# A change to a kernel

A Trainium2 kernel in Tile for eight cores. Each change is traced through the code before it is run; then its result is given, and at the end why.

## The inputs

From the reference program:

~~~python
D_MODEL = 1024
BATCH = 1
SEQ = 256
DEPTH = 2
CTX_LEN = 256
GRID_W = 64
N_MOD = 9
D_FF = 2816
NORM_EPS = 1e-6
RWKV_HEAD = 64
D_RWKV = 3 * D_MODEL // 4
RWKV_HEADS = D_RWKV // RWKV_HEAD
DECAY_RANK = 64
ICLR_RANK = 64
GATE_RANK = 128
DECAY_SCALE = 0.606531
GN_EPS = 64e-5
D_FOURIER = D_MODEL // 4
FOURIER_GROUPS = 4
FOURIER_GROUP = D_FOURIER // FOURIER_GROUPS
D_A_IN = 3 * D_RWKV + DECAY_RANK + ICLR_RANK + GATE_RANK
D_EVEN_IN = D_A_IN + D_FOURIER
D_MIX_EVEN = D_RWKV + D_FOURIER
D_CONV = 3 * D_MODEL // 4
CONV_WIDTH = 31
POOL_WIDTHS = (2, 4, 8, 16)
D_POOL = D_MODEL // 4
POOL_GROUP = D_POOL // len(POOL_WIDTHS)
D_ODD_IN = 2 * D_CONV + D_POOL
D_MIX_ODD = D_CONV + D_POOL
kernel_name = 'hybrid_rwkv7_fnet_conformer_pool_dit'
~~~

The reference program's inputs, by name, type and shape, before any split over the cores:

~~~text
x: bfloat16 [1, 256, 1024]
c: bfloat16 [1, 1024]
ctx: bfloat16 [1, 256, 1024]
c_ctx: bfloat16 [1024]
ada_w: bfloat16 [2, 1024, 9216]
ada_b: bfloat16 [2, 9216]
norm_g: bfloat16 [2, 3, 1024]
ffn1_w_gu: bfloat16 [2, 1024, 5632]
ffn1_w_down: bfloat16 [2, 2816, 1024]
ffn2_w_gu: bfloat16 [2, 1024, 5632]
ffn2_w_down: bfloat16 [2, 2816, 1024]
e_w_in: bfloat16 [1, 1024, 2816]
e_mu: bfloat16 [1, 2560]
e_w0: bfloat16 [1, 2, 768]
e_w_up: bfloat16 [1, 2, 64, 768]
e_a0: bfloat16 [1, 2, 768]
e_a_up: bfloat16 [1, 2, 64, 768]
e_g_up: bfloat16 [1, 128, 768]
e_k_k: bfloat16 [1, 768]
e_k_a: bfloat16 [1, 768]
e_r_k: bfloat16 [1, 768]
e_gn_w: bfloat16 [1, 768]
e_gn_b: bfloat16 [1, 768]
e_w_out: bfloat16 [1, 1024, 1024]
o_w_in: bfloat16 [1, 1024, 1792]
o_conv_w: bfloat16 [1, 31, 768]
o_conv_b: bfloat16 [1, 768]
o_cnorm_g: bfloat16 [1, 768]
o_pool_w: bfloat16 [1, 4, 64, 64]
o_pool_scale: bfloat16 [1, 256]
o_w_out: bfloat16 [1, 1024, 1024]
final_g: bfloat16 [1024]
~~~

## The kernel

This version passes the check below. Parts that the changes do not touch are left out, as marked.

~~~python
import numpy as np
import ml_dtypes
import concourse.bass as bass
from concourse import mybir
AX = ("core_a", "core_b", "hbm")
G8 = [list(range(8))]
BF = mybir.dt.bfloat16
F32 = mybir.dt.float32
U16 = mybir.dt.uint16
ALU = mybir.AluOpType
ACT = mybir.ActivationFunctionType
MUL, ADD, SUB, MAX = ALU.mult, ALU.add, ALU.subtract, ALU.max
# ... lines 13 to 25 left out
def _consts():
    p = np.arange(128)
    s, t = p[:, None], p[None, :]
    same = (s // 64) == (t // 64)
    cols, off = [], {}
    def put(name, a):
        off[name] = sum(c.shape[1] for c in cols)
        cols.append(np.asarray(a, np.float32).reshape(128, -1))
    put("ident", np.eye(128))
    put("ones", np.ones((128, 128)))
    put("zero", np.zeros((128, 128)))
# ... lines 37 to 52 left out
    cc, sc = np.cos(ang) / 128.0, -np.sin(ang) / 128.0
    put("fc", np.concatenate([np.block([[cc, z], [z, cc]]), np.block([[sc, z], [z, sc]])], 1))
    n = np.arange(256)
    at = 2 * np.pi * np.outer(n, n) / 256.0
    for tt in range(2):
        put("ct%d" % tt, np.cos(at)[tt * 128:(tt + 1) * 128])
        put("st%d" % tt, np.sin(at)[tt * 128:(tt + 1) * 128])
    return np.concatenate(cols, 1).astype(ml_dtypes.bfloat16), off
def _pool_table():
    out = np.zeros((4, 128, 512), np.float32)
    n = 256
    for gi, w in enumerate((2, 4, 8, 16)):
        m = np.zeros((n, n))
        for t in range(n):
            lo, hi = max(t - w // 2, 0), min(t + (w - 1 - w // 2), n - 1)
            m[lo:hi + 1, t] += 1.0 / (hi - lo + 1)
            m[t, t] -= 1.0
        out[gi] = m.reshape(2, 128, n).transpose(1, 0, 2).reshape(128, 512)
    return out.astype(ml_dtypes.bfloat16)
def _core_table():
    out = np.zeros((8, 128, 2), np.float32)
    out[:6, :, 0] = 1.0
    out[6:, :, 1] = 1.0
    return out
def kernel(tc, ins, outs):
    nc = tc.nc
    V, S, PE, GP = nc.vector, nc.scalar, nc.tensor, nc.gpsimd
    carr, coff = _consts()
    cdram = nc.inline_tensor(carr, name="kconst")
    pdram = nc.inline_tensor(_pool_table(), name="kpool")
    mdram = nc.inline_tensor(_core_table(), name="kcore")
    with tc.tile_pool(name="sb", bufs=1) as sb, \
            tc.tile_pool(name="wk", bufs=2) as wk, \
            tc.tile_pool(name="pm", bufs=4, space=bass.MemoryType.PSUM) as pm, \
# ... lines 87 to 111 stand in the diff
            return pm.tile([128, 512], F32, name="mm_%d" % cnt[0], tag="mm")
        def AU():
            cnt[0] += 1
            return px.tile([128, 512], F32, name="au_%d" % cnt[0], tag="au")
        pid = nc.sync.partition_id()
        hc = pid % 6
        pid_a = nc.scalar.partition_id()
        last = {}
        def D(out, in_, after=None):
            i = nc.sync.dma_start(out=out, in_=in_)
            for a in ([] if after is None else [after]):
                tc.add_manual_dep(i.ins, a.ins.name,
                                  mybir.DependencyInfo(mybir.DependencyClass.Sync, mybir.DependencyReason.DATA),
                                  reason="bulk load behind an exchange")
            return i
        cst = T([128, carr.shape[1]], BF, "cst")
        def C(name, n=128):
            return cst[:, coff[name]:coff[name] + n]
        c8 = T([128, 2, 8], BF, "c8")
        vb = T([128, 80], BF, "vb")
        S.dma_start(out=vb[:, 0:18], in_=ins["ada_b"].rearrange("l (j c) -> c (l j)", c=1024)[bass.ds(pid_a * 128, 128), :], allow_slow_non_contiguous=True)
        S.dma_start(out=vb[:, 18:24], in_=ins["norm_g"].rearrange("l n p -> p (l n)"), allow_slow_non_contiguous=True)
        S.dma_start(out=c8[:, 0, :], in_=ins["c"][0, :].rearrange("(p k) -> p k", p=128))
        S.dma_start(out=c8[:, 1, :], in_=ins["c_ctx"][:].rearrange("(p k) -> p k", p=128))
        S.dma_start(out=cst[:, 0:256], in_=cdram[:, 0:256])
        V.memset(vb[:, 24:80], 0.0)
        NV = 80
        vf = T([128, NV], F32, "vf")
        vcol = {}
        nv = [0]
        def vec(eng, name, src, n=1, p0=0, p1=128, after=None):
            vcol[name] = nv[0]
            i = eng.dma_start(out=vb[p0:p1, nv[0]:nv[0] + n], in_=src, allow_slow_non_contiguous=True)
            if after is not None:
# ... lines 146 to 151 left out
        def vv(name, i=0):
            return vf[:, vcol[name] + i:vcol[name] + i + 1]
        vcol["ab0"], vcol["ab1"], vcol["ng"] = 0, 9, 18
        nv[0] = 24
        V.tensor_copy(vf[:, 0:24], vb[:, 0:24])
        ada = {}
        def load_ada(l, js, after=None):
            for j in js:
                ada[l, j] = W([128, 8, 128], BF, "ada", 5)
                D(ada[l, j][:], ins["ada_w"][l, :, bass.ds(j * 1024 + pid * 128, 128)].rearrange("(p k) c -> p k c", p=128), after)
        load_ada(0, (1,))
        xt = [W([128, 2, 128], BF, "xt", 2) for _ in range(2)]
        D(xt[1][:], ins["ctx"][0].rearrange("(q p) c -> p q c", p=128))
        load_ada(0, (0,))
        D(xt[0][:], ins["x"][0].rearrange("(q p) c -> p q c", p=128))
        def load_gu(name, l, after=None, w=None, qs=(0, 1)):
            if w is None:
# ... lines 169 to 173 left out
        def load_dn(name, l, after=None):
# ... lines 175 to 183 left out
        GP.memset(pw[:], 0.0)
        pbm = T([128, 2, 256], BF, "pbm")
        mx = tc.alloc_tile_pool(name="mx", bufs=1)
        ewp = tc.alloc_tile_pool(name="ewp", bufs=1)
        ew = ewp.tile([128, 8, 768], BF, name="ew")
        wuw = mx.tile([128, 2, 128], BF, name="wuw")
        wua = mx.tile([128, 2, 128], BF, name="wua")
        gup = mx.tile([128, 128], BF, name="gup")
        ewo = mx.tile([128, 8, 128], BF, name="ewo")
        xww = mx.tile([128, 2, 256], BF, name="xww")
        GP.memset(wuw[:], 0.0)
        GP.memset(wua[:], 0.0)
        GP.memset(xww[:], 1.0)
        ewin = ins["e_w_in"][0]
        def load_ew(i, o, after=None):
            D(ew[:, :, 128 * i:128 * (i + 1)], ewin[:, bass.ds(o, 128)].rearrange("(k p) c -> p k c", p=128), after)
        def loads_b(after):
            D(cst[:, 256:], cdram[:, 256:], after)
            load_ada(0, (4, 3), after)
# ... lines 203 to 217 left out
        def loads_c(after):
# ... lines 219 to 227 left out
            vec(Q, "cw", ins["o_conv_w"][0].rearrange("w c -> c w"), 31, 0, 96, after=after)
# ... lines 229 to 233 left out
        GP.memset(nhalf[:], -0.5)
# ... lines 235 to 243 left out
        def order(inst, after):
            tc.add_manual_dep(inst.ins, after.ins.name,
                              mybir.DependencyInfo(mybir.DependencyClass.NoSync, mybir.DependencyReason.DATA),
                              reason="issue order")
        def do_mod(l, j, after=None):
            ps = AU()
            for k in range(8):
                m = PE.matmul(ps[:, 0:2], lhsT=ada[l, j][:, k, :], rhs=csil[:, k, :], start=(k == 0), stop=(k == 7))
                if after is not None:
                    order(m, after)
# ... lines 254 to 261 left out
        for s in (1, 0):
            ps = AU()
            for q in range(2):
                PE.matmul(ps[:, q * 128:(q + 1) * 128], lhsT=xt[s][:, q, :], rhs=C("ident"), start=True, stop=True)
# ... lines 266 to 272 left out
        def stats(src, dst, np_=128, eps=1024e-6 / 8):
            sq = W([128, 256], BF, "sq")
            nt = src.shape[-1]
            if np_ < 128:
                V.memset(sq[:], 0.0)
            S.activation(sq[0:np_, 0:nt], src, ACT.Square)
            ps = AU()
            nq = nt // 128
            for q in range(nq):
                PE.matmul(ps[:, q:q + 1], lhsT=sq[:, q * 128:(q + 1) * 128], rhs=C("ones", 1), start=True, stop=True)
            return V.tensor_scalar(dst, ps[:, 0:nq], eps, None, op0=ADD)
        def allgather(pay, w, stream):
            if w == 256:
                ag = W([128, 8, 262], BF, "ag262", 2)[:, :, 0:256]
            else:
                ag = W([128, 8, w], BF, "ag%d" % w, {262: 2, 132: 3, 130: 2}.get(w, 1))[:]
            with tc.collective(replica_groups=G8, shared_outs=[ag], sems=1, stream=stream) as cc:
                inc = cc.remote_dma_broadcast_einops(ag.bitcast(U16), pay[:].bitcast(U16), remote_sem=cc.sems[0], repeat="R p f -> S p R f")
                last["trig"] = cc.last_trigger
                cc.wait_inc(cc.sems[0], inc, acquire=[ag])
            return ag
        def alltoall(src, stream, nt, after=None):
# ... lines 295 to 298 left out
            with tc.collective(replica_groups=G8, shared_outs=[ag], sems=1, stream=stream) as cc:
                inc = cc.remote_dma_broadcast_einops(ag, src[:], remote_sem=cc.sems[0], rearrange="R p S f -> S p R f")
                last["trig"] = cc.last_trigger
                if after is not None:
                    order(cc.last_trigger, after)
                cc.wait_inc(cc.sems[0], inc, acquire=[ag])
            return ag
        def norm_send(s, l, n):
# ... lines 307 to 313 left out
            last["pay%d" % s] = stats(src, pay[:, nt + 2:w].bitcast(F32))
            return allgather(pay, w, "s%d" % s)
        def rstd_tok(st):
            nq = st.shape[-1]
            red = W([128, 2], F32, "red")
            V.reduce_sum(red[:, 0:nq], st.rearrange("p r t -> p t r"), axis=mybir.AxisListType.X)
            rs = W([128, 2], F32, "rs")
            GP.tensor_tensor(rs[:, 0:nq], red[:, 0:nq], nhalf[:, 0:nq], op=ALU.pow)
            return rs
        def rstd_bcast(st, nch):
            nq = st.shape[-1]
# ... lines 325 to 329 left out
            for q in range(nq):
                for e in range(2):
                    PE.matmul(ps[:, q * 128:(q + 1) * 128], lhsT=hl[:, e, q:q + 1].to_broadcast([128, 128]), rhs=C("ident"),
# ... lines 333 to 337 left out
        def ffn(s, l, n, gu, dn, hn, tanh=False, ag=None, mods=(), after=None, bbs=None, own=True):
            nt, ms = NT[s], int(s == 1)
            if ag is None:
# ... lines 341 to 344 left out
            for i, (m0, mn) in enumerate(MT):
# ... lines 346 to 349 left out
                for q, ps, o in ((0, pg, 0), (1, pu, uo)):
                    for k in range(8):
                        last["gu%d" % s] = PE.matmul(ps[0:mn, o:o + nw], lhsT=gu[:, k, q * 352 + m0:q * 352 + m0 + mn], rhs=ag[:, k, 0:nw],
# ... lines 353 to 356 left out
                if rb is None:
                    rb = rstd_bcast(ag[:, :, nt + 2:].bitcast(F32), 1024)
                for i_, mn_, pg_, pu_, uo_ in ev:
                    if own:
                        bb = W([128, 2], F32, "bb", 8)
                        bbs.append(bb)
                        V.tensor_scalar(bb[0:mn_, 0:1], pg_[0:mn_, nt:nt + 1], 0.5 if tanh else 1.0, None, op0=MUL)
                        V.tensor_copy(bb[0:mn_, 1:2], pu_[0:mn_, uo_ + nt:uo_ + nt + 1])
                    bb = bbs[i_]
                    g = W([128, 256], F32, "g", 2)[0:mn_, 0:nt]
                    u = W([128, 256], F32, "u", 2)[0:mn_, 0:nt]
                    sg = W([128, 256], F32, "sg", 2)[0:mn_, 0:nt]
                    V.tensor_tensor(g, pg_[0:mn_, 0:nt], rb[0:mn_, 0:nt], op=MUL)
                    V.tensor_tensor(u, pu_[0:mn_, uo_:uo_ + nt], rb[0:mn_, 0:nt], op=MUL)
                    if tanh:
                        S.activation(sg, g, ACT.Tanh, scale=0.5, bias=bb[0:mn_, 0:1])
                        gb = W([128, 256], F32, "gb", 1)[0:mn_, 0:nt]
                        S.activation(gb, g, ACT.Identity, scale=0.5, bias=bb[0:mn_, 0:1])
                        gu_ = W([128, 256], F32, "g", 2)[0:mn_, 0:nt]
                        V.scalar_tensor_tensor(gu_, u, bb[0:mn_, 1:2], gb, op0=ADD, op1=MUL)
                        V.scalar_tensor_tensor(act[0:mn_, i_, :], sg, 1.0, gu_, op0=ADD, op1=MUL)
                    else:
                        S.activation(sg, g, ACT.Silu, bias=bb[0:mn_, 0:1])
                        V.scalar_tensor_tensor(act[0:mn_, i_, :], u, bb[0:mn_, 1:2], sg, op0=ADD, op1=MUL)
                ev = []
            for j in mods:
                do_mod(l, j)
            yield
            snd = W([128, 8, nt], BF, "snd%d" % nt, 1 if nt == 256 else 2)
            per = 512 // nt
            nb = 8 // per
            for m2 in range(nb):
                ps = MM()
                for e in range(per):
                    m = m2 * per + e
                    for i, (m0, mn) in enumerate(MT):
                        last["dn%d" % s] = PE.matmul(ps[:, e * nt:(e + 1) * nt], lhsT=dn[0:mn, i, m * 128:(m + 1) * 128],
                                                     rhs=act[0:mn, i, :], start=(i == 0), stop=(i == 2))
                dst = snd[:, m2 * per:m2 * per + per, :].rearrange("p a b -> p (a b)")
# ... lines 396 to 402 stand in the diff
            yield
            ps = AU()
            for k in range(8):
                PE.matmul(ps[:, 0:nt], lhsT=C("ident"), rhs=rc[:, k, :], start=(k == 0), stop=(k == 7))
            o = hn[:] if s < 2 else hn[:, (s - 2) * 128:(s - 1) * 128]
            V.scalar_tensor_tensor(o, ps[:, 0:nt], gate[:, l, n, ms:ms + 1], hcur[s], op0=MUL, op1=ADD)
            hcur[s] = o
            yield
        PEQ = {mybir.EngineType.PE}
        def step(g, k=1):
            for _ in range(k):
                next(g)
        def send(s, l, n):
            pays[s] = norm_send(s, l, n)
        def set_halves():
            hcur[2], hcur[3] = h[0][:, 0:128], h[0][:, 128:256]
        def ffn_chain(stages, mods=(), hook=None, fill=lambda: None):
            set_halves()
            gens = []
            hn = None
            for l, n, gu, dn in stages:
                hn = W([128, 256], F32, "h0", 3)
                bbs = []
                gens.append((ffn(2, l, n, gu, dn, hn, bbs=bbs), ffn(3, l, n, gu, dn, hn, bbs=bbs, own=False)))
            for s in (2, 3):
                send(s, *stages[0][0:2])
            step(gens[0][0])
            for i, (a, b) in enumerate(gens):
                nxt = i + 1 < len(gens)
                step(a, 2)
# ... lines 433 to 445 left out
                step(b)
                if nxt:
                    send(3, *stages[i + 1][0:2])
                    fill()
                    if hook is not None:
                        hook(last["pay3"])
            h[0] = hn
        def outproj(pay, w, gcol, s, l):
            ag = allgather(pay, 256, "s%d" % s)
            ps = AU()
            for k in range(8):
                PE.matmul(ps[:, 0:256], lhsT=w[:, k, :], rhs=ag[:, k, :], start=(k == 0), stop=(k == 7))
            hn = W([128, 256], F32, "h%d" % s, 3 - s)
            V.scalar_tensor_tensor(hn[:], ps[:, 0:256], gcol, h[s][:], op0=MUL, op1=ADD)
            h[s] = hn
        half_ka = T([128, 4], F32, "half_ka")
        ha0 = T([128, 2], F32, "ha0")
        mus = T([128, 5, 2], F32, "mus")
        rkb = T([128, 128], BF, "rkb")
        def mixer_consts():
            order(V.tensor_copy(hm[:], C("hm", 2)), last["snd1"])
            order(V.tensor_copy(vf[:, 24:36], vb[:, 24:36]), last["snd1"])
            V.tensor_scalar(half_ka[:, 0:1], vv("e_k_a"), 0.5, None, op0=MUL)
            V.tensor_scalar(half_ka[:, 1:2], vv("e_k_a"), -0.5, 1.0, op0=MUL, op1=ADD)
            V.tensor_scalar(ha0[:], vf[:, vcol["a0"]:vcol["a0"] + 2], 0.5, None, op0=MUL)
            m5 = vf[:, vcol["mu_r"]:vcol["mu_r"] + 5]
            V.tensor_scalar(mus[:, :, 0], m5, -1.0, 1.0, op0=MUL, op1=ADD)
            V.tensor_scalar(mus[:, :, 1], m5, 0.5, None, op0=MUL)
            V.tensor_scalar(rkb[:], C("blk"), vv("e_r_k"), None, op0=MUL)
        def proj(ag, rb, w0, mi):
# ... lines 476 to 495 stand in the diff
            return z
        def rsq_heads(sq, scale, lo, tag):
            ps = AU()
            for q in range(2):
                PE.matmul(ps[:, 2 * q:2 * q + 2], lhsT=sq[:, q * 128:(q + 1) * 128], rhs=C("hm", 2), start=True, stop=True)
            t = W([128, 4], F32, tag + "a", 2)
            V.tensor_scalar(t[:], ps[:, 0:4], scale, lo, op0=MUL, op1=(MAX if scale == 1.0 else ADD))
            t2 = W([128, 4], F32, tag + "b", 2)
            GP.tensor_tensor(t2[:], t[:], nhalf[:], op=ALU.pow)
            wx = W([128, 4, 64], BF, tag + "w", 2)
            V.tensor_copy(wx[:], t2[:].unsqueeze(2).to_broadcast([128, 4, 64]))
            po = AU()
# ... lines 508 to 526 stand in the diff
                    o = pcs[:, d * 256 + q * 128:d * 256 + q * 128 + 128]
                    PE.matmul(o, lhsT=thw[:, q, d, :], rhs=C("mi%d" % d), start=True, stop=False)
                    PE.matmul(o, lhsT=C("ones"), rhs=C("mi%d" % d), start=False, stop=True)
            LS = -0.3032655
            we = T([128, 2, 4, 66], BF, "we")
            GP.memset(we[:], 1.0)
# ... lines 533 to 572 stand in the diff
            qx = T([128, 2, 256], BF, "qx")
# ... lines 574 to 583 stand in the diff
                return a.rearrange("p h (c t) -> p h c t", t=64)
            for d in range(2):
                ex = we[:, d, :, 0:64] if d == 0 else we[:, d, :, 1:65]
                ic = we[:, d, :, 1:65] if d == 0 else we[:, d, :, 0:64]
                for hh in range(2):
                    V.tensor_tensor(pr[:, d, hh, :].rearrange("p (c t) -> p c t", t=64), kke[:, hh, :].rearrange("p (c t) -> p c t", t=64), ex, op=MUL)
# ... lines 590 to 599 stand in the diff
                def later():
                    sgt = W([128, 256], BF, "sgt", 1)
                    S.activation(sgt[:], gd[:], ACT.Tanh, scale=0.5)
                    sgb = W([128, 256], BF, "sgb", 1)
                    V.tensor_scalar(sgb[:], sgt[:], 0.5, 0.5, op0=MUL, op1=ADD)
                    ps = AU()
                    PE.matmul(ps[:, 0:256], lhsT=gup[:], rhs=sgb[:], start=True, stop=True)
                    gg = W([128, 256], F32, "gg", 1)
                    V.tensor_scalar(gg[:], ps[:, 0:256], cm[:, 0:1], None, op0=MUL)
                    ps = AU()
                    PE.matmul(ps[:, 0:256], lhsT=rkb[:], rhs=xx[:], start=True, stop=True)
                    bon = W([128, 256], F32, "bon", 1)
                    V.tensor_tensor(bon[:], ps[:, 0:256], v[:], op=MUL)
                    b1 = W([128, 256], F32, "b1", 1)
                    V.scalar_tensor_tensor(b1[:], bon[:], vv("e_gn_b"), gg[:], op0=ADD, op1=MUL)
                    fb = fourier(fu)
                    bg = W([128, 256], F32, "bg", 1)
                    V.scalar_tensor_tensor(bg[:], fb[:, 0:256], cm[:, 1:2], b1[:], op0=MUL, op1=ADD)
                    gw = W([128, 256], F32, "gw", 1)
# ... lines 619 to 635 stand in the diff
                mk = C("ms%d" % d).unsqueeze(1).to_broadcast([128, 2, 128])
            def bc(m, n):
                return m.unsqueeze(1).to_broadcast([128, n, 128])
            def mv(a):
                return a.rearrange("p (a h) t -> p a h t", a=2) if lat else a
            for b in range(2):
                sl = slice(b * 128, (b + 1) * 128)
                pq, pk = MM(), MM()
                PE.matmul(pq[:, 0:ncol], lhsT=qx[:, d, sl], rhs=pr[:, d, :, sl], start=True, stop=True)
                PE.matmul(pk[:, 0:ncol], lhsT=kx[:, d, sl], rhs=pr[:, d, :, sl], start=True, stop=True)
                V.tensor_tensor(mv(aq[:, b]), mv(pq[:, 0:ncol].rearrange("p (g t) -> p g t", t=128)), mk, op=MUL)
                V.tensor_tensor(mv(ak[:, b]), mv(pk[:, 0:ncol].rearrange("p (g t) -> p g t", t=128)), mk, op=MUL)
                ps = MM()
                PE.matmul(ps[:, 0:128], lhsT=kx[:, d, sl], rhs=C("ident"), start=True, stop=True)
                PE.matmul(ps[:, 128:256], lhsT=qx[:, d, sl], rhs=C("ident"), start=True, stop=True)
                PE.matmul(ps[:, 256:384], lhsT=pr[:, d, 0, sl], rhs=C("ident"), start=True, stop=False)
                PE.matmul(ps[:, 256:384], lhsT=pr[:, d, 1, sl], rhs=C("ident"), start=False, stop=True)
                if b not in ve:
                    PE.matmul(ps[:, 384:512], lhsT=v[:, sl], rhs=C("ident"), start=True, stop=True)
                    t = T([128, 128], BF, "ve")
                    S.copy(t[:], ps[:, 384:512])
                    ve[b] = t
                for c in range(2):
# ... lines 659 to 673 stand in the diff
                b, hh = divmod(u, 2)
                PE.matmul(ps[:, u * 64:(u + 1) * 64], lhsT=ak[:, b, hh, :], rhs=ve[b][:, hh * 64:hh * 64 + 64], start=True, stop=True)
            V.tensor_copy(pb[:, :, 64:128], ps[:, 0:256].rearrange("p (u x) -> p u x", x=64))
            yield
            for l in range(2, 7):
# ... lines 679 to 685 stand in the diff
                for u in range(4):
                    PE.matmul(pb_[:, u * 128:(u + 1) * 128], lhsT=n2[:, u, :], rhs=tt[:, u, :], start=True, stop=True)
                if l < 6:
# ... lines 689 to 716 stand in the diff
                for hh in range(2):
                    r_ = slice(hh * 64, hh * 64 + 64)
                    V.tensor_tensor(rft[r_, :, :], ps[r_, :].rearrange("p (b h t) -> p b h t", b=2, h=2)[:, :, hh, :],
                                    pr[r_, d, 2 + hh, :].rearrange("p (b t) -> p b t", b=2), op=ADD)
                for b in range(2):
                    yo = Y[:].rearrange("p (h t) -> p h t", h=2)[:, :, b * 128:(b + 1) * 128]
# ... lines 723 to 728 stand in the diff
                    PE.matmul(Y[:].rearrange("p (h t) -> p h t", h=2)[:, :, ci * 64:(ci + 1) * 64], lhsT=X[:],
                              rhs=rft[:, b, c * 64:c * 64 + 64].unsqueeze(1).to_broadcast([128, 2, 64]),
                              start=False, stop=False, skip_group_check=True)
                    if ci == (3 if d == 0 else 0):
                        break
                ps = AU()
                PE.matmul(ps[:, 0:128], lhsT=kqe[:, b, c, 0, :], rhs=ve[b][:], start=True, stop=False)
# ... lines 736 to 742 stand in the diff
            res[d] = X
        def lockstep(gens):
            gens = list(gens)
            while gens:
                for g_ in list(gens):
                    try:
                        next(g_)
                    except StopIteration:
                        gens.remove(g_)
        def fourier(u):
            ab = W([128, 2, 256], BF, "fab", 1)
            for tt in range(2):
                ps = AU()
                PE.matmul(ps[:, 0:256], lhsT=u[:, tt * 128:(tt + 1) * 128], rhs=C("fc", 256), start=True, stop=True)
                V.tensor_copy(ab[:, tt, :], ps[:, 0:256])
            ps = AU()
            i = 0
            for tt in range(2):
                for q, nm in ((0, "ct"), (1, "st")):
                    PE.matmul(ps[:, 0:256], lhsT=ab[:, tt, q * 128:(q + 1) * 128], rhs=C("%s%d" % (nm, tt), 256), start=(i == 0), stop=(i == 3))
                    i += 1
            return ps
        w_od = {}
        def hook_ctx(after):
            pass
        def hook_lat(after):
            load_gu("ffn1_w_gu", 0, after, gu0, (1,))
            load_ada(0, (2,), after)
            dn0.append(load_dn("ffn1_w_down", 0, after))
            loads_b(after)
        def loads_d(after):
            D(ewo[:], ins["e_w_out"][0, :, bass.ds(pid * 128, 128)].rearrange("(k p) c -> p k c", p=128), after)
            load_ada(0, (5, 6, 7, 8), after)
# ... lines 776 to 787 left out
            load_ada(1, (0, 1, 2), after)
        dn0 = []
        def ffn_pair():
            hcur[1] = h[1][:]
            set_halves()
            for s in (1, 2, 3):
                send(s, 0, 0)
            hook_lat(last["pay3"])
            h1n = W([128, 256], F32, "h1", 2)
            h0n = W([128, 256], F32, "h0", 3)
            bbs = []
            c = ffn(1, 0, 0, gu0, dn0[0], h1n, True, bbs=[])
            a = ffn(2, 0, 0, gu0, dn0[0], h0n, True, bbs=bbs)
            b = ffn(3, 0, 0, gu0, dn0[0], h0n, True, bbs=bbs, own=False)
            step(c)
            step(a)
            for j in (2, 4, 3):
                do_mod(0, j)
            step(c, 2)
            loads_vec(last["snd1"])
            mixer_consts()
            step(b)
            step(c)
            step(a, 1)
            send(1, 0, 1)
            step(a, 1)
            step(b, 2)
            step(a)
            step(b)
            h[0] = h0n
        with tc.manual_schedule(engines=PEQ):
            ffn_pair()
        loads_c(last["snd3"])
# ... lines 821 to 840 stand in the diff
        V.tensor_copy(yb[64:128, :], Yt[64:128, 256:512])
        pyc = AU()
# ... lines 843 to 873 stand in the diff
        rb = rstd_bcast(ag[:, :, 258:262].bitcast(F32), 1024)
        zz = {}
        for nm, c0, mn in (("gb", 96, 96), ("ga", 0, 96), ("q", 192, 64)):
            ps = MM()
            for k in range(8):
                PE.matmul(ps[0:mn, 0:257], lhsT=ow[:, k, c0:c0 + mn], rhs=ag[:, k, 0:257], start=(k == 0), stop=(k == 7))
            bb = W([128, 1], F32, "ob" + nm, 1)
            if nm == "gb":
                V.tensor_scalar(bb[0:mn], ps[0:mn, 256:257], 0.5, None, op0=MUL)
            else:
                V.tensor_copy(bb[0:mn], ps[0:mn, 256:257])
            t0 = W([128, 256], F32, "ot" + nm, 1)
            V.tensor_tensor(t0[0:mn], ps[0:mn, 0:256], rb[0:mn], op=MUL)
            zz[nm] = (t0, bb)
        th = W([128, 256], F32, "oth", 1)
        S.activation(th[0:96], zz["gb"][0][0:96], ACT.Tanh, scale=0.5, bias=zz["gb"][1][0:96])
        th1 = W([128, 256], F32, "oth1", 1)
        V.tensor_scalar(th1[0:96], th[0:96], 0.5, 0.5, op0=MUL, op1=ADD)
        up = T([96, 288], BF, "up")
        GP.memset(up[:], 0.0)
        V.scalar_tensor_tensor(up[:, 15:271], zz["ga"][0][0:96], zz["ga"][1][0:96], th1[0:96], op0=ADD, op1=MUL)
        qt = T([128, 256], BF, "qt")
        GP.memset(qt[:], 0.0)
        S.activation(qt[0:64], zz["q"][0][0:64], ACT.Identity, bias=zz["q"][1][0:64])
        pc = MM()
        for w in range(31):
            PE.matmul(pc[0:96, 0:256], lhsT=dgw[:, w, :], rhs=up[:, w:w + 256], start=(w == 0), stop=(w == 30))
        u1 = W([128, 256], F32, "u1", 1)
        S.activation(u1[0:96], pc[0:96, 0:256], ACT.Identity, bias=vf[0:96, vcol["cb"]:vcol["cb"] + 1])
# ... lines 903 to 907 left out
        ps = AU()
        for tt in range(2):
            PE.matmul(ps[:, tt * 128:(tt + 1) * 128], lhsT=qt[:, tt * 128:(tt + 1) * 128], rhs=pw[:], start=True, stop=True)
        V.tensor_copy(qm[:].rearrange("p a b -> p (a b)"), ps[:, 0:256])
        ps = AU()
        for tt in range(2):
            PE.matmul(ps[:, 0:256], lhsT=qm[:, tt, :], rhs=pbm[:, tt, :], start=(tt == 0), stop=(tt == 1))
        V.tensor_scalar(mix1[96:128, :], ps[96:128, 0:256], vf[96:128, vcol["ps"]:vcol["ps"] + 1], None, op0=MUL)
# ... lines 916 to 918 left out
        S.activation(mix1[0:96, :], u2[0:96], ACT.Silu, scale=vf[0:96, vcol["cg"]:vcol["cg"] + 1])
        outproj(mix1, owo, gate[:, 1, 1, 0:1], 0, 1)
        for j in (6, 7, 8):
            do_mod(1, j, last["gu3"])
        with tc.manual_schedule(engines=PEQ):
            ffn_chain([(1, 2, w3["gu"], w3["dn"])])
        for q in range(2):
# ... lines 926 to 930 left out
            PE.matmul(ps[:, 0:128], lhsT=fin[:], rhs=C("ident"), start=True, stop=True)
# ... lines 932 to 938 left out
        od.release()
~~~

## The check

Each version is built for the chip and then run in the instruction-level simulator with its race detector on. The run must end, and the outputs must be finite and agree with the reference within bounds. A version can fail by a data race, a semaphore race, a deadlock, NaN or inf, wrong values, a read of memory that it has not written, or a refusal by the build. The simulator fills memory that was never written with NaN and refuses most reads of bytes that still belong to an earlier tile. Tile gives a tile its slot at its first write; tiles of one tag take their slots in the order in which the code first writes them, while other ready work may be reordered; a deadlock over slots is found when the kernel is built. The race detector takes semaphore waits and drains, with what follows from them, as order. Queue order serves between TensorE's matmuls and transposes, except in the row-tile case below; on another engine it does not order a compute instruction's write after an earlier compute instruction's read, whatever the distance. It also counts as data races, when nothing orders them, two engines on one PSUM bank and 32-partition quadrant, reads included; two matmuls from different row tiles of one tiling mode into one bank and quadrant; and two Pool instructions in which different Q7 cores both read or both write the same 16 partitions, the cores being counted from each operand's start partition. A wait on an engine's compute instruction covers its earlier compute instructions. Most reads of SBUF or PSUM bytes last written under another tensor's name are refused, padding included.

## Change 1, to the kernel above

~~~diff
--- before.py
+++ after.py
@@ -87,25 +87,18 @@
             tc.tile_pool(name="px", bufs=3, space=bass.MemoryType.PSUM) as px:
         cnt = [0]
         cur = [sb]
-        SHARE = {}
-        sl = [None]
-        LATE = {"aq4", "ak4", "rft", "gg", "bon", "b1", "bg", "gw", "fab", "sgt", "sgb"}
-        for t in "zt zt1 zsh yn yn2".split():
-            SHARE[t] = ("f1", 4)
-        for t in "lw cs thw".split():
-            SHARE[t] = ("f2", 1)
-        for t, v in (("tha", "tt"), ("kke", "tn"), ("aa", "n2"), ("kf", "n2"), ("bq", "tn"), ("re", "n2"), ("wi", "tt"), ("thw", "tn")):
-            SHARE[t] = (v, 4 if v == "n2" else 6)
         GLOBAL = {"ada", "gu", "dn", "ag262", "ag132", "ag256", "a2a256", "a2a128", "snd256", "snd128", "g", "sg", "u", "act256", "act128", "rb", "dg", "sq", "bb",
                   "h0", "h1", "red", "rs", "pay262", "pay132", "hl", "gb", "xt"}
+        slp = [None]
+        LATE = {"gg", "bon", "b1", "bg", "gw", "fab", "sgt", "sgb", "yn", "yn2"}
         def T(shape, dt=BF, name="t"):
             cnt[0] += 1
             return cur[0].tile(shape, dt, name="%s_%d" % (name, cnt[0]))
-        def W(shape, dt=BF, tag="w", bufs=2):
+        def W(shape, dt=BF, tag="w", bufs=2, pool=None):
             cnt[0] += 1
-            pool = wk if tag in GLOBAL else sl[0] if tag in LATE else cur[0]
-            if tag in SHARE:
-                tag, bufs = SHARE[tag]
+            if pool is not None:
+                return pool.tile(shape, dt, name="%s_%d" % (tag, cnt[0]), tag=tag, bufs=bufs)
+            pool = wk if tag in GLOBAL else slp[0] if tag in LATE else cur[0]
             return pool.tile(shape, dt, name="%s_%d" % (tag, cnt[0]), tag=tag, bufs=bufs)
         def MM():
             cnt[0] += 1
@@ -396,7 +389,7 @@
                 if m2 % 2 == 0:
                     S.copy(dst, ps[:])
                 else:
-                    last["snd%d" % s] = V.tensor_copy(dst, ps[:])
+                    last["dve"] = last["snd%d" % s] = V.tensor_copy(dst, ps[:])
                 if m2 == nb // 2 - 1:
                     yield
             rc = alltoall(snd, "s%d" % s, nt, after)
@@ -476,20 +469,20 @@
             ps = MM()
             for k in range(8):
                 last["proj0"] = PE.matmul(ps[:, 0:257], lhsT=ew[:, k, w0:w0 + 128], rhs=ag[:, k, 0:257], start=(k == 0), stop=(k == 7))
-            bb = W([128, 1], F32, "zb", 3)
+            bb = W([128, 1], F32, "zb", 3, pool=ewp)
             V.tensor_copy(bb[:], ps[:, 256:257])
             if mi is None:
-                t0 = W([128, 256], F32, "zt", 2)
+                t0 = W([128, 256], F32, "zt", 2, pool=ewp)
                 V.tensor_tensor(t0[:], ps[:, 0:256], rb[:], op=MUL)
                 z = T([128, 256], BF, "z")
                 S.activation(z[:], t0[:], ACT.Identity, bias=bb[:])
                 return z
-            zp = W([128, 258], BF, "zp", 3)
+            zp = W([128, 258], BF, "zp", 3, pool=ewp)
             V.tensor_scalar(zp[:, 0:258:257], ps[:, 256:257].to_broadcast([128, 2]), -1.0, None, op0=MUL)
             V.tensor_tensor(zp[:, 1:257], ps[:, 0:256], rb[:], op=MUL)
-            sh = W([128, 256], BF, "zsh", 2)
+            sh = W([128, 256], BF, "zsh", 3, pool=ewp)
             V.tensor_tensor(sh[:], zp[:, 0:256], zp[:, 2:258], op=ADD)
-            t1 = W([128, 256], BF, "zt1", 2)
+            t1 = W([128, 256], BF, "zt1", 3, pool=ewp)
             S.activation(t1[:], zp[:, 1:257], ACT.Identity, scale=mus[:, mi, 0:1], bias=bb[:])
             z = T([128, 256], BF, "z")
             V.scalar_tensor_tensor(z[:], sh[:], mus[:, mi, 1:2], t1[:], op0=MUL, op1=ADD)
@@ -508,19 +501,22 @@
             for q in range(2):
                 PE.matmul(po[:, q * 128:(q + 1) * 128], lhsT=wx[:, 2 * q:2 * q + 2, :].rearrange("p h x -> p (h x)"), rhs=C("ident"), start=True, stop=True)
             return po
-        def features(s):
+        def features(s, f):
             lat = s == 0
             ag = pays[s]
             rb = rstd_bcast(ag[:, :, 258:262].bitcast(F32), 1024)
-            f = {}
+            yield
             wad = proj(ag, rb, 384, 3)
+            yield
             k = proj(ag, rb, 128, 1)
+            yield
             S.activation(xww[0:64, s, :], wad[0:64, :], ACT.Tanh)
             pw_ = MM()
             for q in range(2):
                 PE.matmul(pw_[:, q * 256:(q + 1) * 256], lhsT=xww[:, s, q * 128:(q + 1) * 128], rhs=wuw[:].rearrange("p d c -> p (d c)"), start=True, stop=True)
-            thw = W([128, 2, 2, 128], BF, "thw")
+            thw = W([128, 2, 2, 128], BF, "thw", 1, pool=ewp)
             S.activation(thw[:].rearrange("p q d c -> p (q d c)"), pw_[:], ACT.Tanh, scale=0.5)
+            yield
             pcs = MM()
             for d in range(2):
                 for q in range(2):
@@ -533,40 +529,44 @@
             c4 = pcs[:].rearrange("p (d c t) -> p d c t", d=2, t=64)
             S.activation(we[:, 0, :, 1:65], c4[:, 0], ACT.Exp, scale=LS)
             S.activation(we[:, 1, :, 0:64], c4[:, 1], ACT.Exp, scale=LS)
-            wi = W([128, 2, 256], BF, "wi")
+            wi = W([128, 2, 256], BF, "wi", 1, pool=ewp)
             S.activation(wi[:].rearrange("p d t -> p (d t)"), pcs[:], ACT.Exp, scale=-LS)
             wcs = T([128, 2, 4, 1], F32, "wcs")
             S.activation(wcs[:, 0], c4[:, 0, :, 63:64], ACT.Exp, scale=LS)
             S.activation(wcs[:, 1], c4[:, 1, :, 0:1], ACT.Exp, scale=LS)
             f["wcs"] = wcs
-            kkr = W([128, 256], BF, "kkr")
+            yield
+            kkr = W([128, 256], BF, "kkr", 1, pool=ewp)
             V.tensor_scalar(kkr[:], k[:], vv("e_k_k"), None, op0=MUL)
-            sq = W([128, 256], BF, "kksq")
+            sq = W([128, 256], BF, "kksq", 1, pool=ewp)
             V.tensor_tensor(sq[:], kkr[:], kkr[:], op=MUL)
             prn = rsq_heads(sq, 1.0, 1e-24, "rn")
+            yield
             pa_ = MM()
             for d in range(2):
                 PE.matmul(pa_[:, d * 256:(d + 1) * 256], lhsT=wua[:, d, :], rhs=wad[:], start=True, stop=True)
-            tha = W([128, 2, 256], BF, "tha")
+            tha = W([128, 2, 256], BF, "tha", 1, pool=ewp)
             for d in range(2):
                 S.activation(tha[:, d, :], pa_[:, d * 256:(d + 1) * 256], ACT.Tanh, bias=ha0[:, d:d + 1], scale=0.5)
             v = proj(ag, rb, 256, 2)
+            yield
             f["k"], f["v"] = k, v
             if lat:
                 f["r"] = proj(ag, rb, 0, 0)
-            kk = W([128, 256], BF, "kk")
+            kk = W([128, 256], BF, "kk", 1, pool=ewp)
             V.tensor_tensor(kk[:], kkr[:], prn[:, 0:256], op=MUL)
-            kke = W([128, 2, 256], BF, "kke")
+            yield
+            kke = W([128, 2, 256], BF, "kke", 1, pool=ewp)
             for hh in range(2):
                 V.tensor_scalar(kke[:, hh, :], kk[:], hm[:, hh:hh + 1], None, op0=MUL)
-            aa = W([128, 2, 256], BF, "aa")
+            aa = W([128, 2, 256], BF, "aa", 1, pool=ewp)
             V.tensor_scalar(aa[:], tha[:], 0.5, 0.5, op0=MUL, op1=ADD)
-            kf = W([128, 2, 256], BF, "kf")
+            kf = W([128, 2, 256], BF, "kf", 1, pool=ewp)
             V.tensor_scalar(kf[:], tha[:], half_ka[:, 0:1], half_ka[:, 1:2], op0=MUL, op1=ADD)
             def b2(t):
                 return t[:].unsqueeze(1).to_broadcast([128, 2, 256])
             kd = T([128, 2, 256], BF, "kd")
-            bq = W([128, 2, 256], BF, "bq")
+            bq = W([128, 2, 256], BF, "bq", 1, pool=ewp)
             V.tensor_tensor(kd[:], kf[:], b2(k), op=MUL)
             V.tensor_tensor(bq[:], aa[:], b2(kk), op=MUL)
             kx = T([128, 2, 256], BF, "kx")
@@ -574,10 +574,11 @@
             last["kx%d" % s] = V.tensor_tensor(kx[:], kd[:], wi[:], op=MUL)
             V.tensor_tensor(qx[:], bq[:], wi[:], op=MUL)
             f["kx"], f["qx"] = kx, qx
+            yield
             ng_ = 4 if lat else 2
             pr = T([128, 2, ng_, 256], BF, "pr")
             if lat:
-                re = W([128, 2, 256], BF, "re", 1)
+                re = W([128, 2, 256], BF, "re", 1, pool=ewp)
                 for hh in range(2):
                     S.activation(re[:, hh, :], f["r"][:], ACT.Copy, scale=hm[:, hh:hh + 1])
             def v5(a):
@@ -590,10 +591,11 @@
                     if lat:
                         V.tensor_tensor(pr[:, d, 2 + hh, :].rearrange("p (c t) -> p c t", t=64), re[:, hh, :].rearrange("p (c t) -> p c t", t=64), ic, op=MUL)
             f["pr"] = pr
+            yield
             if lat:
-                ksum = W([128, 256], BF, "ksum", 1)
+                ksum = W([128, 256], BF, "ksum", 1, pool=ewp)
                 GP.tensor_tensor(ksum[:], kd[:, 0, :], kd[:, 1, :], op=ADD)
-                xx = W([128, 256], BF, "xx", 1)
+                xx = W([128, 256], BF, "xx", 1, pool=ewp)
                 last["xx"] = GP.tensor_tensor(xx[:], ksum[:], f["r"][:], op=MUL)
                 gd = proj(ag, rb, 512, 4)
                 fu = proj(ag, rb, 640, None)
@@ -619,17 +621,17 @@
                     V.tensor_scalar(gw[:], gg[:], vv("e_gn_w"), None, op0=MUL)
                     f["bg"], f["gw"] = bg, gw
                 f["later"] = later
-            return f
         def scan_group(s, d, f, X, Y, res):
             lat = s == 0
+            P_ = slp[0] if lat else mx
             pr, kx, qx, v = f["pr"], f["kx"], f["qx"], f["v"]
             ng_ = 4 if lat else 2
             ncol = ng_ * 128
             ve = f.setdefault("ve", {})
-            kqe = W([128, 2, 2, 2, 128], BF, "kqe", 3)
-            pb = W([128, 4, 128], BF, "pb", 4)
-            aq = W([128, 2, ng_, 128], BF, "aq%d" % ng_, 2)
-            ak = W([128, 2, ng_, 128], BF, "ak%d" % ng_, 2)
+            kqe = W([128, 2, 2, 2, 128], BF, "kqe", 2, pool=P_)
+            pb = W([128, 4, 128], BF, "pb", 2, pool=P_)
+            aq = W([128, 2, ng_, 128], BF, "aq%d" % ng_, 2, pool=P_)
+            ak = W([128, 2, ng_, 128], BF, "ak%d" % ng_, 2, pool=P_)
             if lat:
                 mk = C("ms%d" % d, 256).rearrange("p (a t) -> p a t", a=2).unsqueeze(2).to_broadcast([128, 2, 2, 128])
             else:
@@ -659,15 +661,15 @@
                     S.activation(kqe[:, b, c].rearrange("p a x -> p (a x)"), ps[:, 0:256], ACT.Copy, scale=hm[:, c:c + 1])
                 S.copy(pb[:, 2 * b:2 * b + 2, 0:64], ps[:, 256:384].rearrange("p (h x) -> p h x", x=64))
             yield
-            li = W([128, 4, 128], BF, "li", 4)
+            li = W([128, 4, 128], BF, "li", 2, pool=P_)
             V.tensor_tensor(li[:].rearrange("p (b h) t -> p b h t", b=2), aq[:, :, 0:2, :],
                             C("ident").unsqueeze(1).unsqueeze(1).to_broadcast([128, 2, 2, 128]), op=ADD)
-            tt = W([128, 4, 128], BF, "tt", 6)
+            tt = W([128, 4, 128], BF, "tt", 4, pool=P_)
             V.tensor_tensor(tt[:], li[:], bc(C("sn1"), 4), op=MUL)
             ps = MM()
             for u in range(4):
                 PE.matmul(ps[:, u * 128:(u + 1) * 128], lhsT=tt[:, u, :], rhs=C("ident"), start=True, stop=True)
-            tn = W([128, 4, 128], BF, "tn", 6)
+            tn = W([128, 4, 128], BF, "tn", 4, pool=P_)
             S.copy(tn[:].rearrange("p u t -> p (u t)"), ps[:])
             ps = MM()
             for u in range(4):
@@ -679,7 +681,7 @@
                 pn = MM()
                 for u in range(4):
                     PE.matmul(pn[:, u * 128:(u + 1) * 128], lhsT=li[:, u, :], rhs=tn[:, u, :], start=True, stop=True)
-                n2 = W([128, 4, 128], BF, "n2", 4)
+                n2 = W([128, 4, 128], BF, "n2", 3, pool=P_)
                 V.tensor_tensor(n2[:], pn[:].rearrange("p (u t) -> p u t", u=4), bc(C("sn%d" % l), 4), op=MUL)
                 yield
                 pb_ = MM()
@@ -689,28 +691,28 @@
                     pa_ = MM()
                     for u in range(4):
                         PE.matmul(pa_[:, u * 128:(u + 1) * 128], lhsT=tt[:, u, :], rhs=n2[:, u, :], start=True, stop=True)
-                    tn = W([128, 4, 128], BF, "tn", 6)
+                    tn = W([128, 4, 128], BF, "tn", 4, pool=P_)
                     S.copy(tn[:].rearrange("p u t -> p (u t)"), pa_[:])
-                tt = W([128, 4, 128], BF, "tt", 6)
+                tt = W([128, 4, 128], BF, "tt", 4, pool=P_)
                 S.copy(tt[:].rearrange("p u t -> p (u t)"), pb_[:])
                 yield
             ps = MM()
             for u in range(4):
                 last["tt%d" % s] = PE.matmul(ps[:, u * 128:(u + 1) * 128], lhsT=tt[:, u, :], rhs=pb[:, u, :], start=True, stop=True)
-            ge = W([128, 2, 128], BF, "ge", 4)
-            he = W([128, 2, 128], BF, "he", 4)
+            ge = W([128, 2, 128], BF, "ge", 2, pool=P_)
+            he = W([128, 2, 128], BF, "he", 2, pool=P_)
             p4 = ps[:].rearrange("p (u x) -> p u x", u=4)
             S.mul(ge[:].rearrange("p b (h x) -> p (b h) x", h=2), p4[:, :, 0:64], -1.0)
             V.tensor_scalar(he[:].rearrange("p b (h x) -> p (b h) x", h=2), p4[:, :, 64:128], -1.0, None, op0=MUL)
             yield
-            phi = W([128, 4, 128], BF, "phi", 4)
+            phi = W([128, 4, 128], BF, "phi", 2, pool=P_)
             for b in range(2):
                 pp = MM()
                 PE.matmul(pp[:, 0:256], lhsT=C("ident"), rhs=bc(C("ident"), 2), start=True, stop=False)
                 PE.matmul(pp[:, 0:256], lhsT=ge[:, b, :], rhs=kqe[:, b, :, 1, :], start=False, stop=True)
                 S.copy(phi[:, 2 * b:2 * b + 2, :].rearrange("p c x -> p (c x)"), pp[:, 0:256])
             if lat:
-                rft = W([128, 2, 128], BF, "rft", 2)
+                rft = W([128, 2, 128], BF, "rft", 2, pool=P_)
                 ps = MM()
                 for b in range(2):
                     PE.matmul(ps[:, b * 256:(b + 1) * 256], lhsT=ge[:, b, :], rhs=aq[:, b, 2:4, :], start=True, stop=True)
@@ -723,6 +725,7 @@
                     PE.matmul(yo, lhsT=ve[b][:], rhs=ak[:, b, 2:4, :], start=False, stop=False, skip_group_check=True)
                     PE.matmul(yo, lhsT=he[:, b, :], rhs=aq[:, b, 2:4, :], start=False, stop=False, skip_group_check=True)
             yield
+            X = X[d] if lat else None
             for ci in (range(4) if d == 0 else range(3, -1, -1)):
                 b, c = divmod(ci, 2)
                 if lat:
@@ -736,7 +739,7 @@
                 PE.matmul(ps[:, 0:128], lhsT=kqe[:, b, c, 1, :], rhs=he[:, b, :], start=False, stop=(X is None))
                 if X is not None:
                     PE.matmul(ps[:, 0:128], lhsT=phi[:, ci, :], rhs=X[:], start=False, stop=True)
-                Xn = W([128, 128], BF, "X%d" % d, 3)
+                Xn = W([128, 128], BF, "X%d" % d, 3, pool=P_)
                 V.scalar_tensor_tensor(Xn[:], ps[:, 0:128], f["wcs"][:, d, ci, :], C("blk"), op0=MUL, op1=MUL)
                 X = Xn
                 yield
@@ -821,20 +824,26 @@
         cur[0] = mx
         pays[0] = norm_send(0, 0, 1)
         loads_d(last["pay0"])
-        f_c = features(1)
-        f_l = features(0)
+        f_c, f_l = {}, {}
+        for _ in features(1, f_c):
+            pass
+        Xs = [None, None]
+        sc = [scan_group(1, d, f_c, None, None, Xs) for d in range(2)]
+        fl = features(0, f_l)
+        for _ in fl:
+            for g_ in sc:
+                next(g_)
         for j in (5, 6, 7, 8):
             do_mod(0, j, last["proj0"])
         order(V.tensor_copy(vf[:, 36:NV], vb[:, 36:NV]), last["kx0"])
         ewp.release()
-        sl[0] = tc.alloc_tile_pool(name="sl", bufs=1, reuse_waits="tile")
-        Xs = [None, None]
-        lockstep([scan_group(1, d, f_c, None, None, Xs) for d in range(2)])
+        slp[0] = tc.alloc_tile_pool(name="sl", bufs=1, reuse_waits="tile")
         Yt = px.tile([128, 512], F32, name="Yt", tag="Y", bufs=1)
-        order(PE.matmul(Yt[:], lhsT=C("zero"), rhs=C("ct0", 512), start=True, stop=False, skip_group_check=True), last["tt1"])
+        order(PE.matmul(Yt[:], lhsT=C("zero"), rhs=C("ct0", 512), start=True, stop=False, skip_group_check=True), last["proj0"])
+        lsc = [scan_group(0, d, f_l, Xs, Yt, [None, None]) for d in range(2)]
+        lockstep(sc + lsc)
         for j in (0, 1, 2):
             do_mod(1, j, last["tt1"])
-        lockstep([scan_group(0, d, f_l, Xs[d], Yt, [None, None]) for d in range(2)])
         f_l["later"]()
         yb = W([128, 256], BF, "yb", 1)
         S.copy(yb[0:64, :], Yt[0:64, 0:256])
@@ -843,31 +852,32 @@
         PE.matmul(pyc[:, 0:256], lhsT=C("cmat"), rhs=yb[:], start=True, stop=True)
         ysq = W([128, 256], BF, "ysq", 1)
         last["mixA"] = S.activation(ysq[:], pyc[:, 0:256], ACT.Square)
-        yn = W([128, 256], F32, "yn", 1)
+        yn = W([128, 256], F32, "bon", 1)
         V.tensor_tensor(yn[:], pyc[:, 0:256], f_l["gw"][:], op=MUL)
         pyr = rsq_heads(ysq, 1.0 / 64.0, 64e-5, "gn")
-        yn2 = W([128, 256], F32, "yn2", 1)
+        yn2 = W([128, 256], F32, "b1", 1)
         V.tensor_tensor(yn2[:], yn[:], pyr[:, 0:256], op=MUL)
         mix = T([128, 256], BF, "mix")
         last["mix"] = V.tensor_tensor(mix[:], yn2[:], f_l["bg"][:], op=ADD)
         outproj(mix, ewo, gate[:, 0, 1, 0:1], 0, 0)
-        sl[0].release()
+        slp[0].release()
         mx.release()
         od = tc.alloc_tile_pool(name="od", bufs=1, reuse_waits="tile")
         cur[0] = od
-        load_ada(1, (3, 4, 5, 6, 7, 8))
+        load_ada(1, (3, 4, 5))
         dgw = T([96, 31, 96], BF, "dgw")
         taps = list(range(31))
         def filler():
             for _ in range(6):
                 if taps:
                     w = taps.pop(0)
-                    order(GP.tensor_scalar(dgw[:, w, :], cst[0:96, coff["ident"]:coff["ident"] + 96],
-                                           vf[0:96, vcol["cw"] + w:vcol["cw"] + w + 1], None, op0=MUL), last["trig"])
+                    order(V.tensor_scalar(dgw[:, w, :], cst[0:96, coff["ident"]:coff["ident"] + 96],
+                                           vf[0:96, vcol["cw"] + w:vcol["cw"] + w + 1], None, op0=MUL), last["dve"])
         w3 = {}
         def loads_3(after):
             w3["gu"] = load_gu("ffn2_w_gu", 1, after)
             w3["dn"] = load_dn("ffn2_w_down", 1, after)
+            load_ada(1, (6, 7, 8), after)
         with tc.manual_schedule(engines=PEQ):
             ffn_chain([(0, 2, w_od["gu1"], w_od["dn1"]), (1, 0, w_od["gu2"], w_od["dn2"])], [[], [(1, 3), (1, 4), (1, 5)]], loads_3, filler)
         ag = norm_send(0, 1, 1)
~~~

### Trace

1. Hunks in order.
 (a) Helpers: `SHARE` goes, so tags no longer alias. `sl` becomes `slp`, `LATE` changes, and `W` gains `pool=`.
 (b) ffn: also records `last["dve"]`.
 (c) proj: zb, zt, zp, zsh and zt1 go to `ewp`.
 (d) features: becomes a generator filling `f`; its temporaries thw, wi, kkr, kksq, tha, kk, kke, aa, kf, bq, re, ksum and xx go to `ewp`.
 (e) scan_group: tiles go to `P_` (`mx` for the context, `slp[0]` for the latent), with fewer buffers; `X` is read late from `Xs`.
 (f) Main: context scans run beside `features(0)`, then `lockstep(sc + lsc)`. The zero matmul into Yt is ordered after proj0.
 (g) yn and yn2 take tags "bon" and "b1".
 (h) `load_ada(1, (6, 7, 8))` moves into `loads_3`; the dgw taps move from GpSimd to VectorE.

2. Generator counts. `features` yields after rb, wad, k, thw, wcs, prn, v, kk, qx and pr, which is 10. The context scan yields once after pb and kqe, once after the second pb half, 2 x 5 in `for l in range(2, 7)`, once after he, once after phi, and 4 times in the chain: 18. Does `next(g_)` in `for _ in fl` hit StopIteration? Ten calls are fewer than 18, so no. Each scan is then inside the l loop, having finished the second yield for l = 5.

3. Is `X = X[d] if lat else None` read before `res[d] = X`? In `lockstep(sc + lsc)`, each context scan has 8 yields left and finishes in round 9. A latent scan passes its 14th yield and reads `Xs[d]` in round 15. The tile is in `mx` under X0 or X1, which is released only after outproj. This closes on the round numbers.

4. `P_ = slp[0] if lat else mx`: is `slp[0]` still None? A latent generator's body starts at its first `next`, inside lockstep, after `slp[0] = tc.alloc_tile_pool(...)`. The dictionary entries `f["pr"]`, `f["kx"]`, `f["qx"]` and `f["v"]` exist because `fl` was exhausted. Closed.

5. Smaller rings in a scan pool. Two directions share each pool. kqe, pb, aq, ak, li, ge, he and phi have 2 slots for one tile per direction. tt has 4 slots: first writes go d0 t0, d1 t0, d0 t1, d1 t1, d0 t2. The fifth needs d0 t0, whose last readers are `pb_` and `pa_` of the step that writes d0 t1, so it is freed earlier. The same holds for tn. n2 with 3 slots: the fourth (d1, l = 3) reuses d0's l = 2 tile, read by `pb_` and `pa_` a step before. X0 and X1 have 3 slots each, and a chain keeps two alive. No cycle.

6. PSUM. prn is an AU bank held from yield 6 to the kk instruction after yield 7. The context scans in those trips use only MM, being in the l loop, and proj uses MM. The AU ring has 3 banks, so holding one does not block. Yt is the fourth px bank; 4 + 3 + 1 = 8. Its zeroing matmul is now ordered after `last["proj0"]`, an earlier PE instruction; no cycle.

7. The `ewp` tiles and their last reads. `ewp.release()` comes after `features(0)` and the `do_mod` calls. In proj, `z = T(...)` is in `cur[0]`, which is mx, so wad, k, v, r, gd and fu survive. kd, kx, qx, pr, we and wcs are also T. wi, bq, re, kke, tha, aa, kf, kk and ksum are last read inside features. Another one is
 `xx = W([128, 256], BF, "xx", 1, pool=ewp)`,
 written by `last["xx"] = GP.tensor_tensor(xx[:], ksum[:], f["r"][:], op=MUL)`. Is it read later?

8. It is: `later()` holds `PE.matmul(ps[:, 0:256], lhsT=rkb[:], rhs=xx[:], ...)`, and `f_l["later"]()` is called after `lockstep(sc + lsc)`, long after `ewp.release()` and after the sl pool took over that space. Before the change xx came from `cur[0]`, mx, which outlives `later`. So a tile of a released pool is read after all latent scan tiles have been placed.

9. What follows? Tile generates one release per tile that depends on all its accessors, and `reuse_waits="tile"` makes a tile of sl wait for the old tiles under it. Then xx's bytes are free only after the bon matmul. Which sl tile covers xx? Per partition, ewp, if all of proj's tags are counted first: ew 12288, zb 12, zt 2048, zp 1548, zsh 1536, zt1 1536 gives 18968; thw and wi 21016; kkr and kksq 22040; tha 23064; kk 23576; kke 24600; aa, kf and bq 27672; re 28696; ksum 29208; xx ends at 29720, padding aside.
 sl in order: kqe 4096, pb 2048, aq4 4096, ak4 4096, li 2048, tt 4096, tn 4096, n2 3072 gives 27648; ge 28672; he 29696; phi 31744; then rft 1024, the two X tags 1536 and about 7168 of late tiles, about 41472 in all.
 With a common base, which release followed by allocation on top of mx suggests, xx lies under he or phi. Padding may shift this by a tile, but sl is larger than ewp, so some sl tile covers it, and at that offset it is a scan tile.

10. Could the bon matmul run early and free xx? It needs only rkb, xx and an AU bank. Its `ps = AU()` comes in code after the AU tiles of the latent X chain (`ps = AU()` before `Xn`) and of `do_mod(1, j, ...)`. Tiles of one tag are first written in code order, so its bank waits for the chain's banks to be first written. The chain's first AU matmul, with `rhs=he[:, b, :]`, needs he, and the next ones need phi. he or phi waits for xx's release, the release for the bon matmul, and that matmul for the chain: a cycle over slots, found at build.

11. Were the release instead not to count the later reader, the scan tile would overwrite xx, and the matmul would read bytes last written under another name. A refusal at tracing is the third possibility. The printed release rule, which depends on all accessors, favours the cycle.

12. Remaining places. yn in "bon": bon's last read is b1's instruction. yn2 in "b1": b1's last read is bg's. Both precede, closed. The dgw taps: `V.tensor_scalar` with bf16 SBUF in and out and an fp32 column from `vf`, all from partition 0, is legal on VectorE; per the Trainium skill's VectorE page, two SBUF inputs in one quadrant raise no hang clause. `last["dve"]` is set by an ffn before the first `fill()`.
 ada with 5 slots: 3, 4, 5, 6 and 7 fit; 8 waits for `do_mod(1, 3)` in the second stage, and its load follows gu and dn in `loads_3`, so nothing in the second stage needs a load queued behind it.

13. Ranking: the only fault found is xx living in ewp beyond the pool's release. By Tile's release rule, the slot cycle through he or phi and the AU ring comes first, at build. A stale read or plain refusal is less likely, and a pass would need xx to fall under a tile first written after the bon matmul. The forecast is a deadlock.

Verdict before the run: it deadlocks (chance of passing: 14 in 100).

### Result

The version deadlocked.

~~~text
concourse.bass_interp.DeadlockException: Deadlock detected!
Tile au_443_1756 (needed by I-1757, InstMatmult from kernel.py::738) is waiting for a slot of tag 'au' of pool 'px' (bufs=3); all of that tag's slots are held by au_433_1726, au_435_1731, au_441_1750.
Tile mm_382_1552 (needed by I-1554, InstMatmult from kernel.py::647) is waiting for a slot of tag 'mm' of pool 'pm' (bufs=4); all of that tag's slots are held by mm_377_1534, mm_378_1535, mm_379_1540, mm_381_1551.
Tile ada_553_2138 (needed by I-2139, InstDMACopy from kernel.py::114) is waiting for a slot of tag 'ada' of pool 'wk' (bufs=5); all of that tag's slots are held by ada_169_838, ada_170_840, ada_171_842, ada_551_2134, ada_552_2136.
If the tiles on a line above must be live at the same time, raise bufs= for their tag or give some of them another tag.
Core 0, ins I-1510, BassTilePoolBoundary (release boundary of pool ewp) from kernel.py::839 deadlocked waiting for instruction I-2067, InstMatmult from kernel.py::612 to complete in instruction I-1510
Core 0, ins I-1510, BassTilePoolBoundary (release boundary of pool ewp) from kernel.py::839 deadlocked waiting for instruction I-3720, BassTileRelease from test.py::544 to start in instruction I-1510
Core 0, ins I-1511, BassTilePoolBoundary (alloc boundary of pool sl) from kernel.py::840 deadlocked waiting for instruction I-1510, BassTilePoolBoundary (release boundary of pool ewp) from kernel.py::839 to start in instruction I-1511
Core 0, ins I-1538, InstTensorTensor from kernel.py::648 deadlocked waiting for instruction I-1511, BassTilePoolBoundary (alloc boundary of pool sl) from kernel.py::840 to complete in instruction I-1538
Core 0, ins I-1539, InstTensorTensor from kernel.py::649 deadlocked waiting for instruction I-1511, BassTilePoolBoundary (alloc boundary of pool sl) from kernel.py::840 to complete in instruction I-1539
[cut]
~~~

## Trying a fix

Steps 8 to 10 found it: the ewp release I-1510 waits for I-2067, the `rhs=xx[:]` matmul at 612, and the sl boundary I-1511 stops I-1538 and I-1539. The mm, au and ada lines follow. A repair can give `xx` a pool that outlives `later()`: mx.

~~~diff
--- before.py
+++ after.py
@@ -596,5 +596,5 @@
                 ksum = W([128, 256], BF, "ksum", 1, pool=ewp)
                 GP.tensor_tensor(ksum[:], kd[:, 0, :], kd[:, 1, :], op=ADD)
-                xx = W([128, 256], BF, "xx", 1, pool=ewp)
+                xx = W([128, 256], BF, "xx", 1)
                 last["xx"] = GP.tensor_tensor(xx[:], ksum[:], f["r"][:], op=MUL)
                 gd = proj(ag, rb, 512, 4)
~~~

Without `pool=ewp`, `xx` falls to `cur[0]`, which is mx and is released after `later()`. The other printed ewp tiles are last read inside `features`, so the ewp release no longer waits for code behind the latent scans. The cost is 512 bytes per partition in mx beside the context scan tiles; the space total rests partly on omitted lines. A race or a slot cycle in the new interleaving or the ada ring, hidden so far, is the larger risk. Chance of passing: 72 in 100.

The patched version passed the check.

The run confirms that keeping `xx` in mx removes the deadlock, and no race, slot cycle or lack of space showed behind it; the patched version was not run on a chip. The patch cures the fault for the check. It adds no order and gives up only the placement of `xx` in ewp, at 512 bytes per partition in mx. The pool `sb`, which also outlives `later()`, would be another place. Nor must a repair change the pool: doing the `rhs=xx[:]` matmul before `ewp.release()` would also take the late reader away. Neither was run.

## Why change 1 failed

The deciding rule is that, while the build orders the instructions, a release boundary waits for the last reader of every tile in its pool, and a pool allocated over it waits for that whole boundary. The message shows both waits, in spite of `reuse_waits="tile"`. The late reader of `xx` cannot go first: its `au` tile comes in the code behind those of the scan chains, and one of these, `au_443_1756`, itself waits with all three slots held. Before the change `xx` came from `cur[0]`, then `mx`, which is released only after `outproj`, so its late reader held up no pool that the latent scans needed.

On a chip. The build stops while the instructions are being ordered, so no program exists and nothing reaches a chip.

The trace in hindsight. The forecast was right, by the right cause: step 8, `xx` read after `ewp.release()`.

Step 9 is false in "xx lies under he or phi" as the place of the block: the message has the writes of `aq` and `ak` waiting on the whole alloc boundary. On the trace's own offsets, `aq` (6144 to 10240) lies under `ew`, not `xx`. Its reading that `reuse_waits="tile"` makes a tile of `sl` wait only for the old tiles under it does not hold for the ordering of the instructions in this build, and so step 13's remark that a pass would need `xx` to fall under a late tile falls too.

Step 10 is false in "The chain's first AU matmul, with `rhs=he[:, b, :]`": the first has `rhs=ve[b][:]`, which needs no `he`. Its conclusion still holds, because in the latent chain that matmul reads `kqe`, which lies in `sl`. What the step leaves out is the full `mm` ring, which likely also keeps the context scans from their `he`, so that their chain tiles hold the `au` slots.

Of step 11's alternatives neither came about: the build ended in the deadlock. The common base in step 9 was a guess.

To carry over. When temporaries move into a pool that is released earlier, list the last reader of each one, including readers inside closures called later. If a reader stands after the release and can get its slot only behind work that writes a pool allocated over the released one, the boundaries form a cycle.
